# A change to a kernel

A Trainium2 kernel in Tile. Each change is traced through the code before it is run; then its result is given, and at the end why.

## The inputs

From the reference program:

~~~python
D_MODEL = 1024
BATCH = 1
SEQ = 512
DEPTH = 2
N_META = 16
MIX_WIDTH = D_MODEL
FOX_WIDTH = MIX_WIDTH // 2
RET_WIDTH = MIX_WIDTH - FOX_WIDTH
FOX_HEAD_DIM = 64
FOX_HEADS = FOX_WIDTH // FOX_HEAD_DIM
RET_HEADS = 4
RET_HEAD_DIM = RET_WIDTH // RET_HEADS
D_FF = -(-8 * D_MODEL // (3 * 256)) * 256
BLOCK_Q = 128
RET_CHUNK = 128
ROPE_BASE = 10000.0
EPS = 1e-6
FGATE_BIAS_MEAN = 3.0
RET_LOG_GAMMA = tuple(math.log(1.0 - 2.0 ** (-5 - h)) for h in range(RET_HEADS))
IN_SIZES = (FOX_WIDTH, FOX_WIDTH, FOX_WIDTH, FOX_HEADS, RET_WIDTH, RET_WIDTH, RET_WIDTH, RET_WIDTH)
IN_COLS = sum(IN_SIZES)
SPLIT_POINTS = tuple(int(v) for v in np.cumsum(IN_SIZES)[:-1])
kernel_name = "hymba_fox_retnet_hybrid"
_drawn_inputs = setup_inputs
def setup_inputs(seed: int = 0) -> dict:
    key = jax.random.key(seed)
    ks = jax.random.split(key, 12)
    f32 = jnp.float32
    x = jax.random.normal(ks[0], (BATCH, SEQ, D_MODEL), f32)
    meta_tokens = jax.random.normal(ks[1], (N_META, D_MODEL), f32)
    attn_norm = 1.0 + 0.02 * jax.random.normal(ks[2], (DEPTH, D_MODEL), f32)
    w_in = jax.random.normal(ks[3], (DEPTH, D_MODEL, IN_COLS), f32) * D_MODEL ** -0.5
    b_fgate = FGATE_BIAS_MEAN + 0.5 * jax.random.normal(ks[4], (DEPTH, FOX_HEADS), f32)
    ret_gn = 1.0 + 0.02 * jax.random.normal(ks[5], (DEPTH, RET_WIDTH), f32)
    w_out = jax.random.normal(ks[6], (DEPTH, MIX_WIDTH, D_MODEL), f32) * MIX_WIDTH ** -0.5
    ffn_norm = 1.0 + 0.02 * jax.random.normal(ks[7], (DEPTH, D_MODEL), f32)
    w_gate = jax.random.normal(ks[8], (DEPTH, D_MODEL, D_FF), f32) * D_MODEL ** -0.5
    w_up = jax.random.normal(ks[9], (DEPTH, D_MODEL, D_FF), f32) * D_MODEL ** -0.5
    w_down = jax.random.normal(ks[10], (DEPTH, D_FF, D_MODEL), f32) * D_FF ** -0.5
    final_norm = 1.0 + 0.02 * jax.random.normal(ks[11], (D_MODEL,), f32)
    return {"x": x, "meta_tokens": meta_tokens, "attn_norm": attn_norm, "w_in": w_in,
            "b_fgate": b_fgate, "ret_gn": ret_gn, "w_out": w_out, "ffn_norm": ffn_norm,
            "w_gate": w_gate, "w_up": w_up, "w_down": w_down, "final_norm": final_norm}
def setup_inputs(seed=0):
    import zlib
    import numpy as np
    out = dict(_drawn_inputs(seed))
    spreads = {}
    factors = {'ret_gn': 4.224, 'ffn_norm': 2.727, 'final_norm': 2.824}
    for name, (base, spread) in spreads.items():
        noise = np.random.default_rng([zlib.crc32(name.encode()), seed]).standard_normal(out[name].shape)
        drawn = base * np.exp(spread * noise) if base else spread * noise
        out[name] = __import__('jax').numpy.asarray(drawn.astype(out[name].dtype))
    for name, factor in factors.items():
        out[name] = (out[name] * factor).astype(out[name].dtype)
    return out
~~~

## The kernel

This version passes the check below.

~~~python
import math
from contextlib import ExitStack
import numpy as np
import concourse.bass as bass
import concourse.tile as tile
from concourse import mybir
from concourse._compat import with_exitstack
F32 = mybir.dt.float32
F32R = mybir.dt.float32r
AF = mybir.ActivationFunctionType
ALU = mybir.AluOpType
D = 1024
NK = D // 128
SEQ = 512
META = 16
T = SEQ + META
DEPTH = 2
FH = 8
FP = FH // 2
RH = 4
DFF = 2816
NF = DFF // 128
ROUNDS = ((0, 8), (8, 16), (16, 22))
EPS = 1e-6
NBLK = SEQ // 128
PAD = 128 - META
TP = PAD + T
GAMMA = tuple(1.0 - 2.0 ** (-5 - h) for h in range(RH))
NEG = -1.0e30
HALF = T // 2
@with_exitstack
def hybrid_kernel(ctx, tc, x_t, w_in, w_fl, w_out, w_gate, w_up, w_down, vecs, b_fg, rope, decay, mask, ident, out_t):
    nc = tc.nc
    const = ctx.enter_context(tc.tile_pool(name="const", bufs=1))
    state = ctx.enter_context(tc.tile_pool(name="state", bufs=1))
    wp = ctx.enter_context(tc.tile_pool(name="wp", bufs=2))
    att = ctx.enter_context(tc.tile_pool(name="att", bufs=1))
    tmp = ctx.enter_context(tc.tile_pool(name="tmp", bufs=2))
    psd = ctx.enter_context(tc.tile_pool(name="psd", bufs=2, space=bass.MemoryType.PSUM))
    psa = ctx.enter_context(tc.tile_pool(name="psa", bufs=4, space=bass.MemoryType.PSUM))
    h = [state.tile([128, T], F32, name=f"h{k}") for k in range(NK)]
    idt = const.tile([128, 128], F32, name="idt")
    nc.gpsimd.dma_start(idt, ident)
    msk = const.tile([128, 128], F32, name="msk")
    nc.gpsimd.dma_start(msk, mask)
    vec = const.tile([128, vecs.shape[1]], F32, name="vec")
    nc.sync.dma_start(vec, vecs)
    bfg = const.tile([FH, DEPTH], F32, name="bfg")
    nc.gpsimd.dma_start(bfg, b_fg)
    ones = const.tile([128, 128], F32R, name="ones")
    nc.vector.memset(ones.bitcast(F32), 1.0)
    epsc = const.tile([128, 1], F32, name="epsc")
    nc.vector.memset(epsc, EPS)
    onec = const.tile([128, 1], F32, name="onec")
    nc.vector.memset(onec, 1.0)
    p_tiles = [state.tile([128, TP], F32, name=f"p{i}") for i in range(4)]
    pm_tiles = [state.tile([META, 128], F32, name=f"pm{i}") for i in range(2)]
    vt_tiles = [state.tile([128, TP], F32, name=f"vt{i}") for i in range(1)]
    for t in vt_tiles + pm_tiles + p_tiles:
        nc.vector.memset(t, 0.0)
    rot = {"p": 0, "pm": 0, "vt": 0}
    def take(lst, key):
        t = lst[rot[key] % len(lst)]
        rot[key] += 1
        return t
    def sv(t, real, p0=0, p1=128):
        if real:
            return t[p0:p1, META:T]
        return t[p0:p1, 0:T].rearrange("p (a b) -> p a b", a=2)
    def pv(ps, real, p0=0, p1=128):
        if real:
            return ps[p0:p1, 0, 0:SEQ]
        return ps[p0:p1, :, 0:HALF]
    def pieces(real):
        if real:
            return [(META, T)]
        return [(0, HALF), (HALF, T)]
    def vcol(c):
        return vec[:, c:c + 1]
    def split(hi, lo, src):
        nc.scalar.copy(hi, src)
        nc.vector.tensor_sub(lo, src, hi.bitcast(F32))
    jobs = []
    def fetch(j):
        job = jobs[j]
        if "raw" not in job:
            n = job["src"].shape[1]
            job["raw"] = wp.tile([128, NK, 128], F32, name="raw", tag="raw", bufs=3)
            for c0 in range(0, n, 4 if j == 0 else n):
                c1 = min(n, c0 + (4 if j == 0 else n))
                nc.sync.dma_start(job["raw"][:, c0:c1], job["src"][:, c0:c1])
    def convert(j):
        if j >= len(jobs) or "w" in jobs[j]:
            return
        job = jobs[j]
        fetch(j)
        n = job["src"].shape[1]
        hi = wp.tile([128, NK, 128], F32R, name="whi", tag="whi")
        lo = wp.tile([128, NK, 128], F32R, name="wlo", tag="wlo")
        sub = nc.gpsimd.tensor_sub if job["pool"] else nc.vector.tensor_sub
        for c0 in range(0, n, 4):
            c1 = min(n, c0 + 4)
            nc.scalar.copy(hi[:, c0:c1], job["raw"][:, c0:c1])
            sub(lo[:, c0:c1], job["raw"][:, c0:c1], hi[:, c0:c1].bitcast(F32))
        job["w"] = (hi, lo)
    def dense_steps(src, parts, pool=False, banks=False):
        j = len(jobs)
        jobs.append({"src": src, "pool": pool})
        def chunk(k0, k, n, xs, cols, ps, done):
            def go():
                convert(j)
                if k + k0 == 0:
                    convert(j + 1)
                if k == 0:
                    t = [psum_a() for _ in cols] if banks else psum()
                    ps.append(t)
                    ps.append(t if banks else [t[:, b] for b in range(2)])
                hi, lo = jobs[j]["w"]
                xh, xl = xs(k)
                for i, (w, x) in enumerate(((hi, xh), (hi, xl), (lo, xh))):
                    for b, (c0, c1) in enumerate(cols):
                        nc.tensor.matmul(ps[1][b][:, 0:c1 - c0], w[:, k0 + k, :], x[:, c0:c1],
                                         start=(k == 0 and i == 0), stop=(k == n - 1 and i == 2))
                if k == n - 1:
                    done(ps[0])
            return go
        steps = []
        for k0, xs, n, cols, done in parts:
            ps = []
            steps += [chunk(k0, k, n, xs, cols, ps, done) for k in range(n)]
        return steps
    def run(steps):
        for f in steps:
            f()
    def spread(steps, a, b):
        d = (b - a) / max(len(steps) - 1, 1)
        return [(a + i * d, f) for i, f in enumerate(steps)]
    def merge(base, *placed):
        todo = sorted((p for group in placed for p in group), key=lambda p: p[0])
        out = []
        for i, f in enumerate(base):
            while todo and todo[0][0] <= i:
                out.append(todo.pop(0)[1])
            out.append(f)
        return out + [f for _, f in todo]
    def psum():
        return psd.tile([128, 2, 512], F32, name="psd", tag="psd")
    def psum_a():
        return psa.tile([128, 512], F32, name="psa", tag="psa")
    tags = {"tq": ("w", 5), "xsw": ("w", 5), "sq": ("w", 5), "sd": ("w", 5), "ol": ("w", 5), "z": ("w", 5),
            "z2": ("w", 5), "sqh": ("w", 5), "sql": ("w", 5), "r": ("w", 5),
            "mixt": ("mixt", 1), "vr": ("vr", 1), "d": ("d", 2), "sg": ("sg", 1), "R": ("R", 1), "nwt": ("nwt", 1), "ss": ("nwt", 1)}
    def tt(name, dt=F32):
        tag, bufs = tags[name]
        return tmp.tile([128, T], dt, name=name, tag=tag, bufs=bufs)
    def at(tag, dt=F32R, shape=(128, T), bufs=None):
        return att.tile(list(shape), dt, name=tag, tag=tag, bufs=bufs)
    def col_parts(src, cols):
        c_all = slice(cols[0][0], cols[-1][1])
        sh = tt("sqh", F32R)
        sl = tt("sql", F32R)
        split(sh[:, c_all], sl[:, c_all], src[:, c_all])
        return sh, sl
    def col_rstd(parts, n, cols, rname):
        c_all = slice(cols[0][0], cols[-1][1])
        views = [psum_a()[:, 0:c1 - c0] for c0, c1 in cols]
        for i, s in enumerate(parts):
            for v, (c0, c1) in zip(views, cols):
                nc.tensor.matmul(v, ones, s[:, c0:c1], start=(i == 0), stop=(i == 1))
        r = tt(rname)
        a = tt("nwt")
        for v, (c0, c1) in zip(views, cols):
            nc.scalar.activation(r[:, c0:c1], v, AF.Ln, bias=epsc, scale=1.0 / n)
        nc.scalar.activation(r[:, c_all], r[:, c_all], AF.Exp, scale=-0.5)
        nc.vector.tensor_mul(a[:, c_all], r[:, c_all], r[:, c_all])
        for v, (c0, c1) in zip(views, cols):
            nc.vector.scalar_tensor_tensor(a[:, c0:c1], v, n * EPS, a[:, c0:c1], ALU.add, ALU.mult)
        nc.vector.scalar_tensor_tensor(r[:, c_all], a[:, c_all], 3.0 * n, r[:, c_all], ALU.subtract, ALU.mult)
        return r
    RSC = -1.0 / (2.0 * D)
    FULL = ((0, HALF), (HALF, T))
    REAL = ((META, T),)
    def scale_split(st, gcol, cols):
        c = slice(cols[0][0], cols[-1][1])
        st["x"] = []
        for k in range(NK):
            xh = state.tile([128, T], F32R, name=f"xh{k}", tag=f"xh{k}")
            xl = state.tile([128, T], F32R, name=f"xl{k}", tag=f"xl{k}")
            g = vcol(gcol + k)
            nc.scalar.activation(xh[:, c], h[k][:, c], AF.Copy, scale=g)
            nc.vector.scalar_tensor_tensor(xl[:, c], h[k][:, c], g, xh[:, c].bitcast(F32),
                                           ALU.mult, ALU.subtract)
            st["x"].append((xh, xl))
    def squares(st, cols):
        c = slice(cols[0][0], cols[-1][1])
        acc = tt("ss")
        for k in range(NK):
            if k == 0:
                nc.scalar.activation(acc[:, c], h[0][:, c], AF.Square)
            else:
                sq = tt("sq")
                nc.scalar.activation(sq[:, c], h[k][:, c], AF.Square)
                nc.vector.tensor_add(acc[:, c], acc[:, c], sq[:, c])
        st["parts"] = col_parts(acc, cols)
    def rstd(st, cols, rname="R"):
        st["R"] = col_rstd(st["parts"], D, cols, rname)
    FTAGS = [(f"mxh{i}", f"mxl{i}") for i in range(4)] + [("qs0", "qs1"), ("kh0", "kh1"), ("kl0", "kl1"),
                                                          ("rqh", "rql")]
    def f_tile(i):
        return at(FTAGS[i][0]), at(FTAGS[i][1])
    V_ATTN, V_FFN, V_FIN, V_GN = 0, 2 * NK, 4 * NK, 5 * NK
    ROWS = ((0, 64), (64, 128))
    def forget_gates(l, st):
        wfr = wp.tile([128, NK, FH], F32, name="wfr", tag="wfr", bufs=1)
        nc.sync.dma_start(wfr, w_fl[l])
        wf = at("pth", shape=(128, NK, 128))
        nc.gpsimd.memset(wf.bitcast(F32), 0.0)
        split(wf[:, :, 0:FH], wf[:, :, 32:32 + FH], wfr)
        psf = [psum_a() for _ in FULL]
        for i in range(2 * NK):
            k, part = i // 2, i % 2
            for ps, (c0, c1) in zip(psf, FULL):
                nc.tensor.matmul(ps[:, 0:c1 - c0], wf[:, k, :], st["x"][k][part][:, c0:c1],
                                 start=(i == 0), stop=(i == 2 * NK - 1))
        z = tt("z")[0:FH]
        z2 = tt("z2")[0:FH]
        for ps, (c0, c1) in zip(psf, FULL):
            nc.scalar.copy(z2[:, c0:c1], ps[32:32 + FH, 0:c1 - c0])
            nc.vector.tensor_add(z[:, c0:c1], ps[0:FH, 0:c1 - c0], z2[:, c0:c1])
        st["z"] = z
    def forget_sums(l, st):
        z = st["z"]
        z2 = tt("z2")[0:FH]
        nbfg = tmp.tile([FH, 1], F32, name="nbfg", tag="nbfg")
        nc.vector.tensor_scalar_mul(nbfg, bfg[:, l:l + 1], -1.0)
        nc.vector.scalar_tensor_tensor(z, z, RSC, st["R"][0:FH, :], ALU.mult, ALU.mult)
        nc.scalar.activation(z2, z, AF.Abs, bias=bfg[:, l:l + 1])
        nc.scalar.activation(z2, z2, AF.Exp, scale=-1.0)
        nc.scalar.activation(z2, z2, AF.Ln, bias=onec[0:FH])
        nc.scalar.activation(z, z, AF.Relu, scale=-1.0, bias=nbfg)
        nc.vector.tensor_add(z, z, z2)
        nc.vector.tensor_tensor_scan(z2, z, z, 0.0, ALU.add, ALU.max)
        st["cdr"] = tc.dram_tile([FH, T], F32, name=f"cdr{l}")
        nc.sync.dma_start(st["cdr"], z2)
    def silu(t, last=False):
        nc.scalar.activation(t, t, AF.Silu)
        if last:
            tc.keep_in_program_order(nc.scalar.preload_act_table_set("natural_log_exp_and_others"))
    def transpose_into(src, offs, parts=128, width=128):
        out = []
        for j0 in range(0, len(offs), 4):
            grp = offs[j0:j0 + 4]
            ps = psum_a()
            for j, o in enumerate(grp):
                nc.tensor.transpose(ps[:, 128 * j:128 * j + parts], src[:, o:o + width], idt[0:parts, 0:parts])
            out.append((j0, len(grp), ps[:, 0:128 * len(grp)].rearrange("p (j q) -> p j q", j=len(grp))))
        return out
    def fox_dense(l, g, ly, real, st):
        QC = REAL if real else FULL
        def q_done(ps):
            tq = tt("tq")
            nc.vector.scalar_tensor_tensor(sv(tq, real), pv(ps, real), RSC / 8.0, sv(ly["R"], real), ALU.mult, ALU.mult)
            st["q"] = []
            for s in range(2):
                t = at(f"qs{s}")
                a0, a1 = ROWS[s]
                b0, b1 = ROWS[1 - s]
                nc.scalar.copy(sv(t, real, a0, a1), sv(tq, real, a0, a1))
                nc.vector.tensor_sub(sv(t, real, b0, b1), sv(tq, real, a0, a1), sv(t, real, a0, a1).bitcast(F32))
                st["q"].append(t)
        def k_done(ps):
            tk = tt("tq")
            nc.vector.scalar_tensor_tensor(sv(tk, False), pv(ps, False), RSC, sv(ly["R"], False), ALU.mult, ALU.mult)
            st["k"] = []
            for s in range(2):
                kh = at(f"kh{s}")
                kl = at(f"kl{s}")
                a0, a1 = ROWS[s]
                for b0, b1 in (ROWS[s], ROWS[1 - s]):
                    nc.scalar.copy(kh[b0:b1, :], tk[a0:a1, :])
                    nc.vector.tensor_sub(kl[b0:b1, :], tk[a0:a1, :], kh[a0:a1, :].bitcast(F32))
                st["k"].append((kh, kl))
        def v_done(ps):
            vt = take(vt_tiles, "vt")
            for t, (c0, c1) in zip(ps, FULL):
                nc.vector.scalar_tensor_tensor(vt[:, PAD + c0:PAD + c1], t[:, 0:c1 - c0], RSC, ly["R"][:, c0:c1],
                                               ALU.mult, ALU.mult)
            st["vt"] = vt
        return [dense_steps(w_in[l, 3 * g + i], [(0, lambda k: ly["x"][k], NK, c, f)], l + g > 0 or i == 2, i == 2)
                for i, (c, f) in enumerate(((QC, q_done), (FULL, k_done), (FULL, v_done)))]
    def fox_steps(g, st, ly, real):
        blocks = list(range(0 if real else -1, NBLK))
        todo = [(s, b) for s in range(2) for b in blocks]
        info = {}
        def values():
            st["v"] = [at(f"vv{s}", shape=(128, 5, 128)) for s in range(2)]
            for j0, n, p3 in transpose_into(st["vt"], [128 * j for j in range(5)]):
                for s in range(2):
                    v = st["v"][s][:, j0:j0 + n]
                    a0, a1 = ROWS[s]
                    b0, b1 = ROWS[1 - s]
                    nc.scalar.copy(v[:, :, a0:a1], p3[:, :, a0:a1])
                    nc.vector.tensor_sub(v[:, :, b0:b1], p3[:, :, a0:a1], v[:, :, a0:a1].bitcast(F32))
            st["mt"] = tt("mixt")
        def span(b):
            nq = META if b < 0 else 128
            nk = META if b < 0 else META + 128 * (b + 1)
            return nq, nk, (0 if b < 0 else META + 128 * b)
        def scores(s, b):
            nq, nk, q0 = span(b)
            if b == blocks[0]:
                bc = at("bc", F32, bufs=2)
                hd = 2 * g + s
                nc.sync.dma_start(bc, ly["cdr"][hd:hd + 1, :].partition_broadcast(128))
                st["bc"] = bc
            bc = st["bc"]
            segs = FULL if nk == T else ((0, nk),)
            pt = take(pm_tiles, "pm") if b < 0 else take(p_tiles, "p")
            mins = []
            for c0, c1 in segs:
                sc = psum_a()
                for i, kk in enumerate(st["k"][s]):
                    nc.tensor.matmul(sc[:, 0:c1 - c0], st["q"][s][:, q0:q0 + 128], kk[:, c0:c1],
                                     start=(i == 0), stop=(i == 1))
                if c1 == nk:
                    diag = sc[0:nq, c1 - c0 - nq:c1 - c0]
                    nc.vector.tensor_add(diag, diag, msk[0:nq, 0:nq])
                nm = tmp.tile([128, 1], F32, name="nmax", tag="nmax", bufs=6)
                nc.vector.tensor_tensor_reduce(pt[:, PAD + c0:PAD + c1], sc[0:nq, 0:c1 - c0], bc[0:nq, c0:c1],
                                               -1.0, 3.0e38, ALU.add, ALU.min, nm[0:nq])
                mins.append(nm)
            nmax = mins[0]
            if len(mins) > 1:
                nc.vector.tensor_tensor(nmax, mins[0], mins[1], ALU.min)
            rsum = tmp.tile([128, 1], F32, name="rsum", tag="rsum", bufs=4)
            pr = pt[:, PAD:PAD + nk]
            nc.scalar.activation(pr, pr, AF.Exp, bias=nmax[0:nq], scale=-1.0, accum_out=rsum[0:nq])
            nc.vector.reciprocal(rsum[0:nq], rsum[0:nq])
            nc.vector.tensor_scalar_mul(pr, pr, rsum[0:nq])
            info[s, b] = pt
        def turn(s, b):
            nq, nk, q0 = span(b)
            if b == blocks[0]:
                st["pt"] = (at("pth", shape=(128, 5, T)), at("ptl", shape=(128, 5, T)))
            pth, ptl = st["pt"]
            for j0, n, p3 in transpose_into(info[s, b], [128 * j for j in range(b + 2)], nq):
                split(pth[:, j0:j0 + n, q0:q0 + nq], ptl[:, j0:j0 + n, q0:q0 + nq], p3[:, :, 0:nq])
        def product(s):
            mt, v, pt = st["mt"], st["v"][s], st["pt"]
            a0, a1 = ROWS[s]
            b0, b1 = ROWS[1 - s]
            ol = tt("ol")
            if not real:
                po = psum_a()
                for i, pp in enumerate(pt):
                    nc.tensor.matmul(po[:, 0:META], v[:, 0, :], pp[:, 0, 0:META], start=(i == 0), stop=(i == 1))
                nc.scalar.copy(ol[a0:a1, 0:META], po[b0:b1, 0:META])
                nc.vector.tensor_add(mt[a0:a1, 0:META], po[a0:a1, 0:META], ol[a0:a1, 0:META])
            po = psum_a()
            for j in range(5):
                c0 = max(0, 128 * (j - 1))
                for i, pp in enumerate(pt):
                    nc.tensor.matmul(po[:, c0:SEQ], v[:, j, :], pp[:, j, META + c0:T],
                                     start=(j == 0 and i == 0), stop=(j == 4 and i == 1))
            nc.scalar.copy(ol[a0:a1, META:T], po[b0:b1, :])
            nc.vector.tensor_add(mt[a0:a1, META:T], po[a0:a1, :], ol[a0:a1, META:T])
            if s == 1:
                mh, ml = f_tile(2 * (g % 2))
                split(sv(mh, real), sv(ml, real), sv(mt, real))
                st["mix"] = (mh, ml)
        steps = []
        n = len(todo)
        lag = 3
        for i in range(n + lag):
            if i < n:
                steps.append(lambda a=todo[i]: scores(*a))
            if i == 1:
                steps.append(values)
            if i >= lag:
                s, b = todo[i - lag]
                if s == 1 and b == blocks[0]:
                    steps.append(lambda: product(0))
                steps.append(lambda a=(s, b): turn(*a))
        steps.append(lambda: product(1))
        cut = len(steps) - lag - 1
        return steps[:cut], steps[cut:]
    KOFF = (0, 128, 256, 384, T - 128)
    def ret_dense(l, hd, ly, real, st, which):
        QC = REAL if real else FULL
        def rope_done(nm, rl):
            def go(ps):
                xsw = tt("xsw")
                nc.scalar.copy(sv(xsw, rl, 0, 64), pv(ps, rl, 64, 128))
                nc.scalar.copy(sv(xsw, rl, 64, 128), pv(ps, rl, 0, 64))
                nc.vector.tensor_mul(sv(xsw, rl), sv(xsw, rl), sv(ly["sr"], rl))
                t1 = tt("tq")
                nc.vector.tensor_mul(sv(t1, rl), pv(ps, rl), sv(ly["cr"], rl))
                nc.vector.tensor_add(sv(t1, rl), sv(t1, rl), sv(xsw, rl))
                th = at(nm + "h")
                tl = at(nm + "l")
                split(sv(th, rl), sv(tl, rl), sv(t1, rl))
                st[nm] = (th, tl)
            return go
        def v_done(ps):
            vr = tt("vr")
            nc.vector.scalar_tensor_tensor(sv(vr, False), pv(ps, False), RSC, sv(ly["R"], False), ALU.mult, ALU.mult)
            st["vr"] = vr
        def g_done(ps):
            sg = tt("sg")
            nc.vector.scalar_tensor_tensor(sv(sg, real), pv(ps, real), RSC, sv(ly["R"], real), ALU.mult, ALU.mult)
            silu(sv(sg, real), True)
            st["sg"] = sg
        base = 3 * FP + 4 * hd
        job = {"q": (0, QC, rope_done("rq", real)), "k": (1, FULL, rope_done("rk", False)),
               "v": (2, FULL, v_done), "g": (3, QC, g_done)}
        return sum([dense_steps(w_in[l, base + job[c][0]], [(0, lambda k: ly["x"][k], NK, job[c][1], job[c][2])], True)
                    for c in which], [])
    def ret_steps(l, hd, st, real):
        QC = REAL if real else FULL
        qlo = META if real else 0
        kept = {}
        def values():
            vh = at("rvh", shape=(128, 5, 128))
            vl = at("rvl", shape=(128, 5, 128))
            vc = at("vc", F32, shape=(128, 5, 128))
            mean = tmp.tile([128, 5, 1], F32, name="mean", tag="mean")
            for j0, n, p3 in transpose_into(st["vr"], KOFF):
                mn = mean[:, j0:j0 + n]
                nc.vector.tensor_reduce(mn, p3, axis=mybir.AxisListType.X, op=ALU.add)
                nc.vector.tensor_scalar_mul(mn, mn, 1.0 / 128.0)
                nc.vector.tensor_sub(vc[:, j0:j0 + n], p3, mn.to_broadcast([128, n, 128]))
            split(vh, vl, vc)
            st["rv"] = (vh, vl)
        def q_start(j):
            return max(qlo, KOFF[j] if j < 4 else SEQ)
        def scores(grp):
            if grp[0] == 0:
                dec = at("dec", F32, (128, T + META), 1)
                nc.gpsimd.dma_start(dec, decay[hd])
                st["dec"] = dec
            dec = st["dec"]
            (qh, ql), (kh, kl) = st["rq"], st["rk"]
            sd = tt("sd")
            used = 0
            ps = None
            reads = []
            for j in grp:
                q0 = q_start(j)
                d0 = T if j == 4 else q0 - KOFF[j]
                n = T - q0
                for c0, c1 in (((0, HALF), (HALF, n)) if n > 512 else ((0, n),)):
                    if ps is None or n > 512:
                        ps = psum_a()
                    off = used if len(grp) > 1 else 0
                    sc = ps[:, off:off + c1 - c0]
                    ko = KOFF[j]
                    for i, (a, b) in enumerate(((kh, qh), (kh, ql), (kl, qh))):
                        nc.tensor.matmul(sc, a[:, ko:ko + 128], b[:, q0 + c0:q0 + c1], start=(i == 0), stop=(i == 2))
                    reads.append((slice(used + c0, used + c1), sc, slice(d0 + c0, d0 + c1)))
                kept[j] = (used, grp[0])
                used += n
            for o, sc, dd in reads:
                nc.vector.tensor_mul(sd[:, o], sc, dec[:, dd])
            sh = at("rsh", bufs=2)
            sl = at("rsl", bufs=2)
            split(sh[:, 0:used], sl[:, 0:used], sd[:, 0:used])
            kept["t", grp[0]] = (sh, sl)
        def product(grp):
            vh, vl = st["rv"]
            if grp[0] == 0:
                st["po"] = psum_a()
                st["d"] = tt("d")
            po, d = st["po"], st["d"]
            for j in grp:
                used, g0 = kept[j]
                sh, sl = kept["t", g0]
                q0 = q_start(j)
                qa = max(q0, META)
                for i, (a, b) in enumerate(((vh, sh), (vh, sl), (vl, sh))):
                    nc.tensor.matmul(po[:, qa - META:SEQ], a[:, j, :], b[:, used + qa - q0:used + T - q0],
                                     start=(j == 0 and i == 0), stop=(j == 4 and i == 2))
                if j == 0 and not real:
                    pm = psum_a()
                    for i, (a, b) in enumerate(((vh, sh), (vh, sl), (vl, sh))):
                        nc.tensor.matmul(pm[:, 0:META], a[:, 0, :], b[:, 0:META], start=(i == 0), stop=(i == 2))
                    nc.scalar.copy(d[:, 0:META], pm[:, 0:META])
                if j == 4:
                    nc.scalar.copy(d[:, META:T], po)
                    sq = tt("sq")
                    nc.scalar.activation(sv(sq, real), sv(d, real), AF.Square)
                    st["parts"] = col_parts(sq, QC)
        def head_norm():
            d = st["d"]
            r = col_rstd(st["parts"], 128, QC, "r")
            gn = tmp.tile([128, 1], F32, name="gn", tag="gn")
            nc.vector.tensor_scalar_mul(gn, vcol(V_GN + l * RH + hd), -1.0 / 256.0)
            nc.vector.scalar_tensor_tensor(sv(d, real), sv(d, real), gn, sv(r, real), ALU.mult, ALU.mult)
        def gate():
            d, sg = st["d"], st["sg"]
            nc.vector.tensor_mul(sv(d, real), sv(d, real), sv(sg, real))
            mh, ml = f_tile(2 * (hd % 2) + 1)
            split(sv(mh, real), sv(ml, real), sv(d, real))
            st["mix"] = (mh, ml)
        G = ((0,), (1,), (2, 3, 4))
        return [values] + [lambda g=g: scores(g) for g in G] + [lambda g=g: product(g) for g in G] + [head_norm, gate]
    def add_h(m, real):
        def go(ps):
            nc.vector.tensor_add(sv(h[m], real), pv(ps, real), sv(h[m], real))
        return go
    def out_proj(l, rnd, mix, real):
        cols = REAL if real else FULL
        xs = lambda k: mix[k]["mix"]
        return sum([dense_steps(w_out[l, rnd, m2], [(4 * s, xs, 4, cols, add_h(2 * m2 + s, real)) for s in range(2)],
                                True) for m2 in range(NK // 2)], [])
    def ffn(l, st, real, last):
        QC = REAL if real else FULL
        xs = lambda k: st["x"][k]
        sgs, acts = {}, {}
        def g_done(f):
            def go(ps):
                sg = tt("sg")
                nc.vector.scalar_tensor_tensor(sv(sg, real), pv(ps, real), RSC, sv(st["R"], real), ALU.mult, ALU.mult)
                silu(sv(sg, real), f == NF - 1)
                sgs[f] = sg
            return go
        def u_done(f, f0):
            def go(ps):
                u = tt("tq")
                nc.vector.scalar_tensor_tensor(sv(u, real), pv(ps, real), RSC, sv(st["R"], real), ALU.mult, ALU.mult)
                nc.vector.tensor_mul(sv(u, real), sv(u, real), sv(sgs[f], real))
                fh, fl = f_tile(f - f0)
                split(sv(fh, real), sv(fl, real), sv(u, real))
                acts[f] = (fh, fl)
            return go
        def add_part(m, c0, c1):
            def go(ps):
                nc.vector.tensor_add(h[m][:, c0:c1], ps[:, 0, 0:c1 - c0], h[m][:, c0:c1])
            return go
        steps = []
        for f0, f1 in ROUNDS:
            for f in range(f0, f1):
                steps += dense_steps(w_gate[l, f], [(0, xs, NK, QC, g_done(f))])
                steps += dense_steps(w_up[l, f], [(0, xs, NK, QC, u_done(f, f0))])
            act = lambda k, f0=f0: acts[f0 + k]
            down = [w_down[l, m, :, f0:f1] for m in range(NK)]
            if last and f1 == NF:
                halves = ((META, META + SEQ // 2), (META + SEQ // 2, T))
                n = f1 - f0
                rnd = []
                for c0, c1 in halves:
                    for m in range(NK):
                        rnd += dense_steps(down[m], [(0, act, n, ((c0, c1),), add_part(m, c0, c1))], m % 2 == 0)
                first = rnd[:2 * n]
                rnd[:2 * n] = first[:n - 1] + first[n:2 * n - 1] + [first[n - 1], first[2 * n - 1]]
                fin = [{}, {}]
                places = []
                for i, late in ((0, 8), (1, 0)):
                    def sums(i=i):
                        squares(fin[i], halves[i:i + 1])
                    def out(i=i):
                        scaled(fin[i], *halves[i])
                        final(fin[i], *halves[i])
                    end = (i + 1) * NK * n
                    places += [(end, sums), (end + late, out)]
                steps += merge(rnd, places)
            else:
                for m in range(NK):
                    steps += dense_steps(down[m], [(0, act, f1 - f0, QC, add_h(m, real))])
        return steps
    gf = const.tile([128, NK], F32, name="gf")
    nc.vector.tensor_scalar_mul(gf, vec[:, V_FIN:V_FIN + NK], RSC)
    def final(st, c0, c1):
        rstd(st, ((c0, c1),), "r")
        for k in range(NK):
            y = st["y"][k][:, c0:c1]
            mul = nc.gpsimd.tensor_mul if k % 3 == 2 else nc.vector.tensor_mul
            mul(y, y, st["R"][:, c0:c1])
            eng = nc.sync if k % 2 else nc.scalar
            eng.dma_start(out_t[k, :, c0 - META:c1 - META], y)
    def scaled(st, c0, c1):
        st["y"] = []
        for k in range(NK):
            y = state.tile([128, T], F32, name=f"y{k}", tag=f"xh{k}")
            nc.scalar.activation(y[:, c0:c1], h[k][:, c0:c1], AF.Copy, scale=gf[:, k:k + 1])
            st["y"].append(y)
    def layer(l):
        real = l == DEPTH - 1
        QC = REAL if real else FULL
        ly, ff = {}, {}
        fox = [{} for _ in range(FP)]
        ret = [{} for _ in range(RH)]
        def ropes():
            for i, n in enumerate(("cr", "sr")):
                t = at(n, F32)
                nc.gpsimd.dma_start(t, rope[i])
                nc.vector.scalar_tensor_tensor(t, t, RSC, ly["R"], ALU.mult, ALU.mult)
                ly[n] = t
        def fd(g):
            return fox_dense(l, g, ly, real, fox[g])
        def rd(hd, which):
            return ret_dense(l, hd, ly, real, ret[hd], which)
        mixes = [[fox[0], ret[0], fox[1], ret[1]], [fox[2], ret[2], fox[3], ret[3]]]
        fs = [fox_steps(g, fox[g], ly, real) for g in range(FP)]
        rs = [ret_steps(l, hd, ret[hd], real) for hd in range(RH)]
        plan = []
        def start():
            if l == 0:
                fetch(0)
                for k in range(NK):
                    nc.sync.dma_start(h[k], x_t[k])
                    if k == 0:
                        fetch(1)
            scale_split(ly, V_ATTN + l * NK, FULL)
            squares(ly, FULL)
        def start_ffn():
            scale_split(ff, V_FFN + l * NK, QC)
            squares(ff, QC)
        q, k, v = fd(0)
        qk = [f for pair in zip(q, k) for f in pair]
        stats = [lambda: rstd(ly, FULL)]
        gates = [lambda: forget_gates(l, ly)]
        sums = [lambda: forget_sums(l, ly)]
        plan = [start]
        if l == 0:
            plan += qk[:-2] + gates + stats + sums + qk[-2:]
        else:
            plan += qk[:6] + stats + gates + sums + qk[6:]
        plan += v + [ropes]
        def ret_places(hd, at_values, at_scores, at_norm, at_gate):
            f = rs[hd]
            return ([(at_values, f[0])] + spread(f[1:4], at_scores, at_scores + 4) +
                    spread(f[4:7], max(at_scores, at_values - 4) + 5, max(at_scores, at_values - 4) + 9) + [(at_norm, f[7]), (at_gate, f[8])])
        for g in range(2):
            main, rest = fs[g]
            plan += merge(rd(g, "vqkg") + sum(fd(g + 1), []),
                          spread(main, 8 if g == 0 else 1, 31), spread(rest, 33, 39),
                          ret_places(g, 13, 33.5, 47.5, 48))
        main, rest = fs[2]
        op = out_proj(l, 0, mixes[0], real)
        op[:8] = op[0:3] + op[4:7] + [op[3], op[7]]
        plan += merge(op + sum(fd(3), []), spread(main, 1, 31), spread(rest, 33, 39))
        main, rest = fs[3]
        base = rd(2, "qkv") + rd(3, "qkv") + rd(2, "g") + rd(3, "g")
        op = out_proj(l, 1, mixes[1], real)
        base += op[0:3] + op[4:7]
        plan += merge(base, spread(main, 1, 46), spread(rest, 48, 56),
                      ret_places(2, 27, 22, 37, 57), ret_places(3, 51.5, 45.5, 61, 64.5))
        plan += [op[3], op[7]] + op[8:]
        up = ffn(l, ff, real, real)
        plan += [start_ffn] + up[:7] + [lambda: rstd(ff, QC)] + up[7:]
        return plan
    plan = [f for l in range(DEPTH) for f in layer(l)]
    nc.scalar.preload_act_table_set("natural_log_exp_and_others")
    with tc.manual_schedule(engines={mybir.EngineType.PE}):
        run(plan)
def _tables():
    inv = (np.float32(10000.0) ** (-np.arange(0, 128, 2, dtype=np.float32) / np.float32(128))).astype(np.float32)
    ang = np.arange(T, dtype=np.float32)[None, :] * inv[:, None]
    cos, sin = np.cos(ang), np.sin(ang)
    rope = np.stack([np.concatenate([cos, cos], 0), np.concatenate([-sin, sin], 0)]).astype(np.float32)
    decay = np.zeros((RH, 128, T + META), np.float64)
    k = np.arange(128)[:, None]
    q = np.arange(T)[None, :]
    for hd in range(RH):
        lg = math.log(GAMMA[hd])
        decay[hd, :, :T] = np.where(q >= k, np.exp(np.maximum(q - k, 0) * lg), 0.0)
        kk = T - 128 + k
        qq = SEQ + np.arange(META)[None, :]
        decay[hd, :, T:] = np.where((qq >= kk) & (kk >= SEQ), np.exp(np.maximum(qq - kk, 0) * lg), 0.0)
    decay = (decay * 128.0 ** -0.5).astype(np.float32)
    mask = np.where(np.arange(128)[None, :] <= np.arange(128)[:, None], 0.0, NEG).astype(np.float32)
    return rope, decay, mask, np.eye(128, dtype=np.float32)
def kernel(x, meta_tokens, attn_norm, w_in, b_fgate, ret_gn, w_out, ffn_norm, w_gate, w_up, w_down, final_norm):
    import concourse.bacc as bacc
    from concourse.bass_utils import run_bass_kernel_spmd
    a = {n: np.asarray(v) for n, v in locals().items()
         if n in ("x", "meta_tokens", "attn_norm", "w_in", "b_fgate", "ret_gn", "w_out", "ffn_norm",
                  "w_gate", "w_up", "w_down", "final_norm")}
    x_t = np.concatenate([a["meta_tokens"], a["x"][0]], 0).T.reshape(NK, 128, T)
    wi = a["w_in"]
    cols = []
    for p in range(FP):
        for o in (0, 512, 1024):
            cols.append(np.arange(o + 128 * p, o + 128 * p + 128))
    for hd in range(RH):
        for o in (1544, 2056, 2568, 3080):
            cols.append(np.arange(o + 128 * hd, o + 128 * hd + 128))
    cols = np.concatenate(cols)
    def tiles(w):
        n = w.shape[2] // 128
        return w.reshape(DEPTH, w.shape[1] // 128, 128, n, 128).transpose(0, 3, 2, 1, 4)
    def col(v):
        return v.reshape(-1, 128).T
    rope, decay, mask, ident = _tables()
    order = [0, 4, 1, 5, 2, 6, 3, 7]
    wo = a["w_out"].reshape(DEPTH, 8, 128, D)[:, order].reshape(DEPTH, 2, 4, 128, 4, 2, 128).transpose(0, 1, 4, 3, 5, 2, 6).reshape(DEPTH, 2, 4, 128, 8, 128)
    ins = {
        "x_t": x_t,
        "w_in": tiles(wi[:, :, cols]),
        "w_fl": wi[:, :, 1536:1544].reshape(DEPTH, NK, 128, FH).transpose(0, 2, 1, 3),
        "w_out": wo,
        "w_gate": tiles(a["w_gate"]),
        "w_up": tiles(a["w_up"]),
        "w_down": tiles(a["w_down"]),
        "vecs": np.concatenate([col(a["attn_norm"]), col(a["ffn_norm"]), col(a["final_norm"]), col(a["ret_gn"])], 1),
        "b_fg": a["b_fgate"].T,
        "rope": rope,
        "decay": decay,
        "mask": mask,
        "ident": ident,
    }
    nc = bacc.Bacc("TRN2", target_bir_lowering=False, num_devices=1)
    arrays, args = {}, []
    for n, v in ins.items():
        v = np.ascontiguousarray(v)
        arrays[n] = v
        args.append(nc.dram_tensor(n, v.shape, mybir.dt.from_np(v.dtype), kind="ExternalInput").ap())
    args.append(nc.dram_tensor("out_t", (NK, 128, SEQ), F32, kind="ExternalOutput").ap())
    with tile.TileContext(nc) as tc:
        hybrid_kernel(tc, *args)
    r = run_bass_kernel_spmd(nc, [arrays], core_ids=[0])
    o = r.results[0]["out_t"]
    return np.ascontiguousarray(o.reshape(D, SEQ).T).reshape(1, SEQ, D)
~~~

## The check

Each version is built for the chip and then run in the instruction-level simulator with its race detector on. The run must end, and the outputs must be finite and agree with the reference within bounds. A version can fail by a data race, a semaphore race, a deadlock, NaN or inf, wrong values, a read of memory that it has not written, or a refusal by the build. The simulator fills memory that was never written with NaN and refuses most reads of bytes that still belong to an earlier tile. Tile gives a tile its slot at its first write; tiles of one tag take their slots in the order in which the code first writes them, while other ready work may be reordered; a deadlock over slots is found when the kernel is built. The race detector takes semaphore waits and drains, with what follows from them, as order. Queue order serves between TensorE's matmuls and transposes, except in the row-tile case below; on another engine it does not order a compute instruction's write after an earlier compute instruction's read, whatever the distance. It also counts as data races, when nothing orders them, two engines on one PSUM bank and 32-partition quadrant, reads included; two matmuls from different row tiles of one tiling mode into one bank and quadrant; and two Pool instructions in which different Q7 cores both read or both write the same 16 partitions, the cores being counted from each operand's start partition. A wait on an engine's compute instruction covers its earlier compute instructions. Most reads of SBUF or PSUM bytes last written under another tensor's name are refused, padding included.

## Change 1, to the kernel above

~~~diff
--- before.py
+++ after.py
@@ -89,28 +89,30 @@
             for c0 in range(0, n, 4 if j == 0 else n):
                 c1 = min(n, c0 + (4 if j == 0 else n))
                 nc.sync.dma_start(job["raw"][:, c0:c1], job["src"][:, c0:c1])
-    def convert(j):
-        if j >= len(jobs) or "w" in jobs[j]:
+    def convert(j, upto=NK):
+        if j >= len(jobs):
             return
         job = jobs[j]
         fetch(j)
         n = job["src"].shape[1]
-        hi = wp.tile([128, NK, 128], F32R, name="whi", tag="whi")
-        lo = wp.tile([128, NK, 128], F32R, name="wlo", tag="wlo")
+        if "w" not in job:
+            job["w"] = (wp.tile([128, NK, 128], F32R, name="whi", tag="whi"),
+                        wp.tile([128, NK, 128], F32R, name="wlo", tag="wlo"))
+            job["split"] = 0
+        hi, lo = job["w"]
         sub = nc.gpsimd.tensor_sub if job["pool"] else nc.vector.tensor_sub
-        for c0 in range(0, n, 4):
+        while job["split"] < min(n, upto):
+            c0 = job["split"]
             c1 = min(n, c0 + 4)
             nc.scalar.copy(hi[:, c0:c1], job["raw"][:, c0:c1])
             sub(lo[:, c0:c1], job["raw"][:, c0:c1], hi[:, c0:c1].bitcast(F32))
-        job["w"] = (hi, lo)
-    def dense_steps(src, parts, pool=False, banks=False):
+            job["split"] = c1
+    def dense_steps(src, parts, pool=False, banks=False, ahead=(1, 4)):
         j = len(jobs)
         jobs.append({"src": src, "pool": pool})
         def chunk(k0, k, n, xs, cols, ps, done):
             def go():
                 convert(j)
-                if k + k0 == 0:
-                    convert(j + 1)
                 if k == 0:
                     t = [psum_a() for _ in cols] if banks else psum()
                     ps.append(t)
@@ -123,6 +125,9 @@
                                          start=(k == 0 and i == 0), stop=(k == n - 1 and i == 2))
                 if k == n - 1:
                     done(ps[0])
+                for half, at_step in enumerate(ahead):
+                    if k0 + k == at_step:
+                        convert(j + 1, 4 * half + 4)
             return go
         steps = []
         for k0, xs, n, cols, done in parts:
@@ -286,7 +291,9 @@
                 nc.vector.scalar_tensor_tensor(vt[:, PAD + c0:PAD + c1], t[:, 0:c1 - c0], RSC, ly["R"][:, c0:c1],
                                                ALU.mult, ALU.mult)
             st["vt"] = vt
-        return [dense_steps(w_in[l, 3 * g + i], [(0, lambda k: ly["x"][k], NK, c, f)], l + g > 0 or i == 2, i == 2)
+        first = l + g == 0
+        return [dense_steps(w_in[l, 3 * g + i], [(0, lambda k: ly["x"][k], NK, c, f)], not first or i == 2, i == 2,
+                            ((), (7, 7))[i] if first and i < 2 else (1, 4))
                 for i, (c, f) in enumerate(((QC, q_done), (FULL, k_done), (FULL, v_done)))]
     def fox_steps(g, st, ly, real):
         blocks = list(range(0 if real else -1, NBLK))
@@ -317,6 +324,7 @@
             segs = FULL if nk == T else ((0, nk),)
             pt = take(pm_tiles, "pm") if b < 0 else take(p_tiles, "p")
             mins = []
+            normalise()
             for c0, c1 in segs:
                 sc = psum_a()
                 for i, kk in enumerate(st["k"][s]):
@@ -335,14 +343,20 @@
             rsum = tmp.tile([128, 1], F32, name="rsum", tag="rsum", bufs=4)
             pr = pt[:, PAD:PAD + nk]
             nc.scalar.activation(pr, pr, AF.Exp, bias=nmax[0:nq], scale=-1.0, accum_out=rsum[0:nq])
-            nc.vector.reciprocal(rsum[0:nq], rsum[0:nq])
-            nc.vector.tensor_scalar_mul(pr, pr, rsum[0:nq])
             info[s, b] = pt
+            info["open"] = (pr, rsum[0:nq])
+        def normalise():
+            if "open" in info:
+                pr, rs = info.pop("open")
+                nc.vector.reciprocal(rs, rs)
+                nc.vector.tensor_scalar_mul(pr, pr, rs)
         def turn(s, b):
             nq, nk, q0 = span(b)
             if b == blocks[0]:
                 st["pt"] = (at("pth", shape=(128, 5, T)), at("ptl", shape=(128, 5, T)))
             pth, ptl = st["pt"]
+            if (s, b) == todo[-2]:
+                normalise()
             for j0, n, p3 in transpose_into(info[s, b], [128 * j for j in range(b + 2)], nq):
                 split(pth[:, j0:j0 + n, q0:q0 + nq], ptl[:, j0:j0 + n, q0:q0 + nq], p3[:, :, 0:nq])
         def product(s):
@@ -624,7 +638,7 @@
         if l == 0:
             plan += qk[:-2] + gates + stats + sums + qk[-2:]
         else:
-            plan += qk[:6] + stats + gates + sums + qk[6:]
+            plan += q[:7] + stats + q[7:] + gates + sums + k
         plan += v + [ropes]
         def ret_places(hd, at_values, at_scores, at_norm, at_gate):
             f = rs[hd]
@@ -651,7 +665,7 @@
         return plan
     plan = [f for l in range(DEPTH) for f in layer(l)]
     nc.scalar.preload_act_table_set("natural_log_exp_and_others")
-    with tc.manual_schedule(engines={mybir.EngineType.PE}):
+    with tc.manual_schedule(engines={mybir.EngineType.PE, mybir.EngineType.DVE, mybir.EngineType.Activation}):
         run(plan)
 def _tables():
     inv = (np.float32(10000.0) ** (-np.arange(0, 128, 2, dtype=np.float32) / np.float32(128))).astype(np.float32)
~~~

### Trace

**Step 1. The diff, hunk by hunk.**
- `convert(j, upto=NK)`: splits a job in pieces of 4 k-tiles and keeps `job["split"]`. Touches tags `whi`, `wlo` (2 slots each) and `raw` (3 slots).
- `dense_steps(..., ahead=(1, 4))`: job j+1 is converted at k-steps 1 and 4 of job j, after that step's matmuls, instead of at step 0.
- `fox_dense`: the first q job gets `ahead=()`, the first k job `(7, 7)`.
- `fox_steps`: reciprocal and scaling are deferred into `normalise()`, through `info["open"]`. Touches `rsum` (4 slots) and the `p`/`pm` tiles.
- `layer`: for l = 1, q and k are no longer interleaved, and the gates come between them.
- `manual_schedule`: the engine set grows from PE to PE, DVE and Activation, so slot waits on all three now sit in code order.

**Step 2. `convert`.** For n = 8, `convert(j+1, 4)` takes c0 = 0, c1 = 4, split = 4; `convert(j+1, 8)` takes 4..8. For n = 6 the second call takes 4..6, because `min(n, upto)` is 6. `go()` opens with `convert(j)`, which finishes anything left. Every byte of `w[:, k0 + k, :]` is written before its matmul in code order. The first `out_proj` job of each call runs its k-steps as 0,1,2,4,5,6,3,7; 1 and 4 both occur. Closed.

**Step 3. `whi` slots at the start.** q (job 0) and k (job 1) interleave and hold both slots. Job 2 is first written at k's step 7, after the matmuls of `qk[-2:]`, so job 0 has no reader left. Job indices follow call order: fd(0) makes 0, 1, 2, and rd(0) makes 3 onward. At l = 1, q finishes before k step 1 converts v. Closed.

**Step 4. `whi` slots in the last down round.** The order is A0..A4, B0..B4, A5, B5 with n = 6. B1 calls `convert(C, 4)` while A5 has not been issued. Can that ACT copy, now in order, block A5? A5 reads A's weights and the activations of f = 21, all written earlier on ACT, DVE and GpSimd. B2..B4 need only B's weights, split during A1 and A4. PE therefore reaches A5, A is released and the copy goes on. No cycle here.

**Step 5. `normalise`.** `scores` number i closes tile i-1; `turn` of tile i-3 follows it. The tail turns are tiles n-3, n-2, n-1. Tile n-3 was closed by an earlier `scores`. The line `if (s, b) == todo[-2]` closes tile n-1 before its own turn. `pm`/`p` tiles rotate over 2 and 4, and at most three await a turn. `rsum` needs two of its 4 slots. Closed.

**Step 6. l = 1 order.** `q[:7] + stats + q[7:]` puts `rstd` before `q_done`, which reads `ly["R"]`. `forget_sums` comes after `gates` and also has R. `sqh`/`sql` of tag `w` are read in `stats`; nothing else of `w` is taken in q[:7]. Closed.

**Step 7. The engine set: which tags have more live tiles in code order than slots?** With only PE in order, an ACT write waiting for a slot could be overtaken by other ACT work. Now it holds back every later ACT instruction. Candidates:
- `sg` (1): ret 2's `g_done` is at base step 55 and its gate at 57; ret 3's `g_done` is at 63. Fits.
- `d` (2): ret 2 runs from 28 to 57, ret 3 from 52.5 to 64.5. Fits.
- `vr` (1): written at 23 and read at 27, then 47 and 51.5. Fits.
- `w` (5): `sqh` and `sql` plus two or so transient tiles. Fits.
- `rsh`/`rsl`: `at("rsh", bufs=2)`, but `G = ((0,), (1,), (2, 3, 4))` makes three tiles per head, and all three `scores` steps stand before the first `product`. Three live, two slots.

**Step 8. `rsh` for heads 0 and 1.** `ret_places(g, 13, 33.5, 47.5, 48)` gives values at 13, scores at 33.5, 35.5, 37.5 and products at 38.5, 40.5, 42.5. The third `split(sh[:, 0:used], ...)` begins with `nc.scalar.copy` into a slot that only `product((0,))` frees. Between them stands base step 38, which is step 6 of a q job with weights already split. `product((0,))` reads `rvh`/`rvl`, written at 13, and the first `rsh`/`rsl`. Its PSUM tiles `po` and `pm` need two of four slots; earlier users, scores(2)'s own `ps` included, are read by instructions placed before the blocked copy. PE gets through, and the slot frees. No cycle for these heads.

**Step 9. `rsh` for head 2.** `ret_places(2, 27, 22, 37, 57)`: `spread(f[1:4], 22, 26)` gives scores at 22, 24, 26. Values go to 27. Products start at max(22, 23) + 5 = 28 and take 28, 30, 32. In code order this is scores(0), scores(1), scores(2), `values`, product(0).

The instructions, with slots:
- scores(0): ACT copies into `rsh` slot A.
- scores(1): ACT copies into slot B.
- scores(2): ACT copy `sh[:, 0:used]` needs A or B. A's last readers are the matmuls `(vh, sh)` and `(vl, sh)` of product(0); B's are in product(1), later still.
- `values`: `split(vh, vl, vc)` is `nc.scalar.copy(vh, vc)` on ACT, after the scores(2) copy.
- product(0): PE reads `vh`, first operand of its first matmul.

Does anything let the copy to `vh` pass? `mybir.EngineType.Activation` is now in the manual set, so it stays behind the scores(2) copy. The ring is: ACT copy of `sh`(2) waits for the release of slot A; the release waits for product(0) on PE; product(0) waits for `vh`; `vh` waits on ACT behind the copy of `sh`(2). DVE adds a second ring: scores(2)'s `tensor_sub` waits for `hi`, and the `tensor_reduce` and `tensor_sub` that make `vc` stand behind it.

**Step 10. Could another route break the ring?** `vh` for head 2 has no other writer; `st["rv"]` is set only in `values`. `rsh` has exactly the two slots given by `bufs=2`, while `att` defaults to one. The Trainium skill's architecture page says each engine has its own instruction stream and synchronizes with the others only by semaphores, so a fixed ACT stream whose head cannot be satisfied stays stopped. Before the change ACT was outside the manual set, so the `vh` copy could go first.

**Step 11. Head 3.** `ret_places(3, 51.5, 45.5, 61, 64.5)`: scores at 45.5, 47.5, 49.5, values at 51.5, product at 52.5. The same ring would form, later.

**Step 12. Weighing.** The new conversion pacing, the deferred scaling and the q/k reorder all close. The enlarged manual set does not: in layer 0, head 2's third `rsh` tile is written before `values` in ACT order while both slots wait for a product that needs `values`. This follows from fixed program order and does not depend on timing. The slot allocator should find it while the kernel is being built, before any value is computed. The remaining doubt is whether the manual mode holds ACT strictly to code order, which its use for PE suggests. The forecast is a deadlock over `rsh` slots.

Verdict before the run: it deadlocks (chance of passing: 6 in 100).

### Result

The version deadlocked.

~~~text
DeadlockException: Deadlock detected!
Tile cr_8413 (needed by I-8414, InstDMACopy from kernel.py::609) is waiting for a slot of tag 'cr' (without tag= or offset=, a tile's tag is its name) of pool 'att' (bufs=1); all of that tag's slots are held by cr_464.
Tile sr_8416 (needed by I-8417, InstDMACopy from kernel.py::609) is waiting for a slot of tag 'sr' (without tag= or offset=, a tile's tag is its name) of pool 'att' (bufs=1); all of that tag's slots are held by sr_467.
Tile raw_3524 (needed by I-3525, InstDMACopy from kernel.py::91) is waiting for a slot of tag 'raw' (without tag= or offset=, a tile's tag is its name) of pool 'wp' (bufs=3); all of that tag's slots are held by raw_3118, raw_3279, raw_3411.
Tile rsh_3148 (needed by I-3150, InstTensorCopy from kernel.py::81) is waiting for a slot of tag 'rsh' (without tag= or offset=, a tile's tag is its name) of pool 'att' (bufs=2); all of that tag's slots are held by rsh_3071, rsh_3101.
Tile dec_8829 (needed by I-8830, InstDMACopy from kernel.py::453) is waiting for a slot of tag 'dec' (without tag= or offset=, a tile's tag is its name) of pool 'att' (bufs=1); all of that tag's slots are held by dec_3459.
If the tiles on a line above must be live at the same time, raise bufs= for their tag or give some of them another tag.
  line 733, in kernel: with tile.TileContext(nc) as tc:
~~~

## Trying a fix

Step 9 found this ring. In the message, rsh_3148, written by the copy at kernel.py::81, is the third score tile; rsh_3071 and rsh_3101 hold both slots of tag 'rsh'. Step 11's head 3 has the same order. The first product must stand before the third scores.

~~~diff
--- before.py
+++ after.py
@@ -643,6 +643,7 @@
         def ret_places(hd, at_values, at_scores, at_norm, at_gate):
             f = rs[hd]
-            return ([(at_values, f[0])] + spread(f[1:4], at_scores, at_scores + 4) +
-                    spread(f[4:7], max(at_scores, at_values - 4) + 5, max(at_scores, at_values - 4) + 9) + [(at_norm, f[7]), (at_gate, f[8])])
+            p = max(at_scores, at_values - 4) + 5
+            return [(at_values, f[0]), (at_scores, f[1]), (at_scores + 2, f[2]), (p, f[4]), (p, f[3]),
+                    (p + 2, f[5]), (p + 4, f[6]), (at_norm, f[7]), (at_gate, f[8])]
         for g in range(2):
             main, rest = fs[g]
~~~

The stable sort puts `product((0,))` before the third `scores` for every head, so slot A's readers precede its next write. Head 2's third scores moves to 28, still before head 3's `rqh` write at 31. `po` now spans that step, two of four `psa` slots with its `ps`. No tile is added, so SBUF is unchanged. The remaining risk is another slot ring that this deadlock hid. Chance of passing: 86 in 100.

The patched version passed the check.

The run confirms that the build finishes and the check passes; the patched version was not run on a chip. The patch cures the fault and keeps every line of change 1, but gives up the third scores ahead of the first product, for heads 0 and 1 too, where Step 8 finds no ring. "must stand before the third scores" is too strong: `values` at 25 for head 2 and before 49.5 for head 3, untried, would also break the ring.

## Why change 1 failed

In an engine held to code order, a write that waits for a slot holds back all its later instructions, so the instruction that frees the slot must not depend on any of them, directly or through another engine. The rule comes from the code and the message. The same placements stand in the passing kernel: only PE was fixed there, and ACT and DVE could run `values` first.

On a chip. The build stops while the instructions are being ordered, so no program exists and nothing reaches a chip.

The trace in hindsight. The forecast before the first run was right, and Step 9 decided it. Step 5 is false twice. "at most three await a turn": after `scores` i and before the turn of i-3, tiles i-3 to i wait, which is four and still fits the `p` rotation. "`rsum` needs two of its 4 slots": `normalise()` runs before the new `rsum` tile, so one is live in code order. Neither alters the finding. Step 7's "two or so transient tiles" is an estimate, not a count. Step 12's doubt, whether manual mode holds ACT to code order, is settled by the deadlock. Step 11's ring for head 3 is not shown by a run; the patched version removes it too.

To carry over. When engines are added to `manual_schedule`, list for each tag the tiles that are live at once in code order. If they exceed `bufs`, check whether the releasing instruction depends, directly or through other engines, on anything that the engine of the waiting write does later.
